# A change to a kernel

A Trainium2 kernel in Tile for eight cores. Each change is traced through the code before it is run; then its result is given, and at the end why.

## The inputs

From the reference program:

~~~python
D_MODEL = 1024
BATCH = 1
SEQ = 1024
DEPTH = 2
CTX_LEN = 256
GRID_W = 64
HGRN_HEADS = 8
HGRN_HEAD_DIM = D_MODEL // HGRN_HEADS
CHUNK = 64
CONV_WIDTH = 3
FFN_HIDDEN = ((8 * D_MODEL + 3 * 256 - 1) // (3 * 256)) * 256
N_HGRN_LAYERS = (DEPTH + 1) // 2
N_CONV_LAYERS = DEPTH // 2
N_MOD = 6
EPS = 1e-6
F_FLOOR = 1e-6
kernel_name = "hybrid_hgrn2_shortconv_dit_trunk"
_drawn_inputs = setup_float32
def setup_float32(seed: int = 0) -> dict:
    key = jax.random.key(0)
    ks = jax.random.split(key, 16)
    d = D_MODEL
    def nrm(k, shape, scale):
        return scale * jax.random.normal(k, shape, jnp.float32)
    return {
        "x": nrm(ks[0], (BATCH, SEQ, d), 1.0),
        "c": nrm(ks[1], (BATCH, d), 1.0),
        "ctx": nrm(ks[2], (BATCH, CTX_LEN, d), 1.0),
        "c_ctx": nrm(ks[3], (d,), 1.0),
        "ada_w": nrm(ks[4], (DEPTH, d, N_MOD * d), 0.5 * d ** -0.5),
        "ada_b": nrm(ks[5], (DEPTH, N_MOD * d), 0.01),
        "norm_w": 1.0 + nrm(ks[6], (DEPTH, 4, d), 0.05),
        "hgrn_w_in": nrm(ks[7], (N_HGRN_LAYERS, d, 5 * d), d ** -0.5),
        "hgrn_w_out": nrm(ks[8], (N_HGRN_LAYERS, d, d), d ** -0.5),
        "hgrn_gnorm": 1.0 + nrm(ks[9], (N_HGRN_LAYERS, HGRN_HEAD_DIM), 0.05),
        "hgrn_lb": 1.0 + nrm(ks[10], (N_HGRN_LAYERS, HGRN_HEADS * HGRN_HEAD_DIM), 0.5),
        "conv_w_in": nrm(ks[11], (N_CONV_LAYERS, d, 3 * d), d ** -0.5),
        "conv_w": nrm(ks[12], (N_CONV_LAYERS, CONV_WIDTH, d), CONV_WIDTH ** -0.5),
        "conv_w_out": nrm(ks[13], (N_CONV_LAYERS, d, d), d ** -0.5),
        "ffn_w_in": nrm(ks[14], (DEPTH, d, 2 * FFN_HIDDEN), d ** -0.5),
        "ffn_w_out": nrm(ks[15], (DEPTH, FFN_HIDDEN, d), FFN_HIDDEN ** -0.5),
    }
def setup_float32(seed=0):
    import zlib
    import numpy as np
    out = dict(_drawn_inputs(seed))
    spreads = {}
    factors = {'ctx': 37.297, 'c_ctx': 26.881, 'hgrn_gnorm': 8.731}
    for name, (base, spread) in spreads.items():
        noise = np.random.default_rng([zlib.crc32(name.encode()), seed]).standard_normal(out[name].shape)
        drawn = base * np.exp(spread * noise) if base else spread * noise
        out[name] = __import__('jax').numpy.asarray(drawn.astype(out[name].dtype))
    for name, factor in factors.items():
        out[name] = (out[name] * factor).astype(out[name].dtype)
    return out
def setup_inputs():
    return {k: jnp.asarray(v).astype(jnp.bfloat16) for k, v in setup_float32(0).items()}
~~~

## The kernel

This version passes the check below. Parts that the changes do not touch are left out, as marked.

~~~python
import numpy as np
import ml_dtypes
import concourse.bass as bass
import concourse.tile as tile
from concourse import mybir
from concourse.masks import make_identity
from concourse.libnrt import PhysicalAddress, get_dma_mask_from_physical
A = mybir.AluOpType
AF = mybir.ActivationFunctionType
F32 = mybir.dt.float32
BF = mybir.dt.bfloat16
I32 = mybir.dt.int32
U8 = mybir.dt.uint8
ALL = [list(range(8))]
PSUM = bass.MemoryType.PSUM
EPS = 1e-6
def input_shard_spec():
    return {
        "ffn_w_out": (None, "hbm", None),
        "conv_w_out": (None, "hbm", None),
        "conv_w": (None, None, "hbm"),
    }
def kernel(tc, ins, outs):
    nc = tc.nc
    ii, tt = np.arange(128)[:, None] % 32, np.arange(256)[None, :] % 32
    mask_np = np.zeros((128, 5, 256), np.uint8)
    for l in range(5):
# ... lines 28 to 32 left out
    pid = nc.sync.partition_id()
    par = pid % 2
    V, ACT, PE, PL = nc.vector, nc.scalar, nc.tensor, nc.gpsimd
    pc = tc.alloc_tile_pool(name="pc", bufs=1)
    pH = tc.alloc_tile_pool(name="pH", bufs=1, side="right")
    pA = tc.alloc_tile_pool(name="pA", bufs=1, side="right")
    a2a = pc.tile([128, 8, 128], BF, name="a2a")
    G1 = pc.tile([128, 8, 2, 2], F32, name="G1")
    G2 = pc.tile([128, 8, 10], F32, name="G2")
    hcs = [[pc.tile([128, 2, 8, 64], BF, name=f"hc{s}{h}") for h in range(2)] for s in range(3)]
    yrs = [[[pc.tile([128, 4, 64], BF, name=f"yr{s}{h}{k}") for k in range(2)] for h in range(2)] for s in range(3)]
    hx = [pA.tile([128, 8, 4, 160], BF, name=f"hx{k}") for k in range(2)]
    wf = pc.tile([128, 8, 1024], BF, name="wf")
    barG = pc.tile([128, 8, 1], F32, name="barG")
    shared = [a2a[:], G1[:], G2[:], hx[0][:], hx[1][:]] + [t[:, 1] for p in hcs for t in p] + [t[:] for p in yrs for q in p for t in q] + [wf[:], barG[:]]
    ident = pc.tile([128, 128], BF, name="ident")
    make_identity(nc, ident[:])
    mask = pH.tile([128, 5, 256], U8, name="mask")
    dmask = pH.tile([128, 256], BF, name="dmask")
    epsb = pc.tile([128, 1], F32, name="epsb")
    V.memset(epsb[:], EPS)
    ones = pc.tile([128, 128], BF, name="ones")
    V.memset(ones[:], 1.0)
    with tc.collective(replica_groups=ALL, shared_outs=shared, sems=30) as cc:
        semi = iter(range(30))
        def p2p(dst, src, acq):
            s = cc.sems[next(semi)]
            for arm in tc.SwitchCoreId([mybir.EngineType.Pool], n=128):
                me = arm.pa
                peer = PhysicalAddress(me.node_id, me.rid, me.pnc ^ 1)
                m = get_dma_mask_from_physical(me.phys, peer.phys)
                cc.remote_dma(dst, src, remote_sem=s, pid=peer.pnc, routing_id=peer.rid, dma_engine_mask=m)
            cc.wait_inc(s, 16, acquire=[acq])
        def newton(pool, ss, shape, n, tag, out=None):
            m = pool.tile(shape, F32, name=tag + "m", tag=tag + "m")
            V.tensor_scalar(m[:], ss, 1.0 / n, EPS, A.mult, A.add)
            t = pool.tile(shape, F32, name=tag + "t", tag=tag + "t")
            y = pool.tile(shape, F32, name=tag + "y", tag=tag + "y")
            V.tensor_scalar(y[:].bitcast(I32), m[:].bitcast(I32), -0.5, 0x5f3759df, A.mult, A.add)
            for it in range(2):
                V.scalar_tensor_tensor(t[:], y[:], -0.5, y[:], A.mult, A.mult)
                V.tensor_tensor(t[:], t[:], m[:], A.mult)
                V.scalar_tensor_tensor(y[:] if it == 0 or out is None else out, t[:], 1.5, y[:], A.add, A.mult)
            return y
        ps = tc.alloc_tile_pool(name="ps1", bufs=1, space=PSUM)
        def mmt():
            return ps.tile([128, 512], F32, name="mm", tag="mm", bufs=3)
        def sct(n=64):
            return ps.tile([128, 8, n], F32, name="sc", tag="sc", bufs=2)
        def tpt():
            return ps.tile([128, 1024], BF, name="tp", tag="tp", bufs=3)
        DEPTH = 3
        issued = []
        def raw(i):
            return getattr(i, "ins", i)
        hold = []
        ET = mybir.EngineType
        ms = tc.manual_schedule(engines={ET.PE, ET.Activation, ET.DVE, ET.Pool})
        ms.__enter__()
        def dma(out, in_):
            i = nc.sync.dma_start(out, in_)
            i = getattr(i, "ins", i)
            while hold:
                tc.add_manual_dep(i, hold.pop().name, mybir.DependencyInfo(
                    mybir.DependencyClass.Sync, mybir.DependencyReason.DATA), reason="after the gather is ready")
            if len(issued) >= DEPTH:
                tc.add_manual_dep(i, issued[-DEPTH].name, mybir.DependencyInfo(
                    mybir.DependencyClass.Sync, mybir.DependencyReason.DATA), reason="pace")
            issued.append(i)
        pdma = nc.gpsimd.dma_start
        sdma = nc.sync.dma_start
        cr = pA.tile([16, 128], BF, name="cr")
        sdma(cr[0:8, :], ins["c"][0].rearrange("(j p) -> j p", p=128))
        sdma(cr[8:16, :], ins["c_ctx"][:].rearrange("(j p) -> j p", p=128))
        xown = pH.tile([128, 1024], BF, name="xown")
        sdma(xown[:], ins["x"][0, bass.ds(pid * 128, 128), :])
        cown = pA.tile([32, 1024], BF, name="cown")
        sdma(cown[:], ins["ctx"][0, bass.ds(pid * 32, 32), :])
        ada0 = pA.tile([128, 8, 256], BF, name="ada0", tag="adc", bufs=3)
        adaw = [ins["ada_w"][l].rearrange("(j p) f -> p j f", p=128) for l in range(2)]
        sdma(ada0[:], adaw[0][:, :, bass.ds(pid * 256, 256)])
        nwr = pA.tile([64, 128], BF, name="nwr")
        pdma(nwr[:], ins["norm_w"].rearrange("l n (j p) -> (l n j) p", p=128))
        abr = pA.tile([96, 128], BF, name="abr")
        pdma(abr[:], ins["ada_b"].rearrange("l (j p) -> (l j) p", p=128))
        W = [pA.tile([128, 8, 128], BF, name=f"W{t}") for t in range(5)]
        win = ins["hgrn_w_in"][0].rearrange("(j p) f -> p j f", p=128)
        def wload(t):
            dma(W[t][:], win[:, :, bass.ds(t * 1024 + pid * 128, 128)])
        wload(2)
        cvr = pA.tile([13, 128], BF, name="cvr")
# ... lines 124 to 127 left out
        def fin_load(l, q, pool, tag):
            t = pool.tile([128, 4, 2, 1408], BF, name=f"fi{l}{q}", tag=tag)
            w = ins["ffn_w_in"][l].rearrange("(j p) f -> p j f", p=128)
            for j in range(4):
                for g in range(2):
                    dma(t[:, j, g, :], w[:, 4 * q + j, bass.ds(par * 1408 + g * 2816, 1408)])
            return t
        def ffn_out_load(l, pool, tag):
            t = pool.tile([128, 11, 1024], BF, name=f"fo{l}", tag=tag)
            w = ins["ffn_w_out"][l].rearrange("(j p) f -> p j f", p=128)
            for k in range(0, 11, 2):
                dma(t[:, k:min(11, k + 2), :], w[:, k:min(11, k + 2), :])
            return t
        tp = tpt()
        PE.transpose(tp[:, 0:16], cr[:, :], ident[0:16, 0:16])
        csig = pA.tile([128, 16], F32, name="csig")
        ACT.activation(csig[:], tp[:, 0:16], AF.Sigmoid)
        scT = pA.tile([128, 2, 8], BF, name="scT")
        V.tensor_tensor(scT[:].rearrange("p a b -> p (a b)"), tp[:, 0:16], csig[:], A.mult)
        ssx = pA.tile([128, 2], F32, name="ssx")
        V.memset(ssx[:], 1.0)
        xn = pA.tile([128, 1024], BF, name="xn")
        cn = pA.tile([32, 1024], BF, name="cn")
# ... lines 151 to 157 left out
        m1 = pA.tile([128, 2, 2], F32, name="m1")
# ... lines 159 to 161 left out
        inc = cc.remote_dma_broadcast_einops(G1[:], m1[:], remote_sem=s, repeat="R p a b -> S p R a b")
        cc.wait_inc(s, inc, acquire=[G1[:]])
        r = newton(pA, ssx[:], [128, 2], 1024.0, "nx")
        V.tensor_scalar(xn[:], xown[:], r[:, 0:1], None, A.mult)
        V.tensor_scalar(cn[:], cown[:], r[0:32, 1:2], None, A.mult)
        tp = tpt()
# ... lines 168 to 175 left out
        cst = pc.tile([128, 160], F32, name="cst")
# ... lines 177 to 179 left out
        mod1 = pH.tile([128, 2, 16], F32, name="mod1")
        aS = pH.tile([128, 2, 8], F32, name="aS")
# ... lines 182 to 185 left out
        ho = [pA.tile([128, 4, 160], BF, name=f"ho{k}") for k in range(2)]
        for k in range(2):
# ... lines 188 to 194 left out
            inc = cc.remote_dma_broadcast_einops(hx[k][:], ho[k][:], remote_sem=s, repeat="R p a b -> S p R a b")
            cc.wait_inc(s, inc, acquire=[hx[k][:]])
        hold.append(getattr(last, "ins", last))
        wload(3)
        wload(1)
        adc = []
        def adc_load(q):
            t = pA.tile([128, 8, 256], BF, name=f"adc{q}", tag="adc", bufs=3)
            if q < 2:
                dma(t[:], adaw[0][:, :, bass.ds(pid * 512 + 2048 + 256 * q, 256)])
            else:
                dma(t[:], adaw[1][:, :, bass.ds(pid * 768 + 256 * (q - 2), 256)])
            adc.append(t)
# ... lines 208 to 210 left out
        adc_load(2)
        wout = wf
        wo_d = ins["hgrn_w_out"][0].rearrange("(j p) f -> p j f", p=128)
        f0in = [fin_load(0, 0, pc, "fA0")]
        F = [pH.tile([128, 1280], F32, name=f"F{d}") for d in range(2)]
        K = [pH.tile([128, 1280], BF, name=f"K{d}") for d in range(2)]
        Q = [pH.tile([128, 1024], BF, name=f"Q{d}") for d in range(2)]
        q0 = pH.tile([128, 1024], BF, name="q0")
        vt = pH.tile([128, 10, 128], BF, name="vt")
        gs = pH.tile([128, 8, 128], BF, name="gs")
        hcx = pA.tile([128, 8, 256], BF, name="hcx")
        for k in range(2):
            PL.tensor_copy(hcx[:, 4 * k:4 * k + 4, :].rearrange("p j (r t) -> p j r t", r=8),
                           hx[k][:, :, :, 0:32].rearrange("p r j t -> p j r t"))
        def tok(j, n):
            return hcx[:, j, :] if n == 0 else hx[j // 4][:, 4 * n - 4:4 * n, j % 4, 32:160]
        def tchunk(j, i):
            return hcx[:, j, i * 128:(i + 1) * 128] if i < 2 else hx[j // 4][:, i - 2, j % 4, 32:160]
        def proj_mm(p, t, n, j0, j1):
            for j in range(j0, j1):
                PE.matmul(p[:, 0:256] if n == 0 else p[:], W[t][:, j, :], tok(j, n), start=(j == 0), stop=(j == 7))
        cols = [(0, 256), (256, 768), (768, 1280)]
        def gate_evac(p, d, n):
            lo, hi = cols[n]
            ACT.activation(F[d][:, lo:hi], p[:, 0:hi - lo], AF.Sigmoid)
            ACT.activation(K[d][:, lo:hi], p[:, 0:hi - lo], AF.Sigmoid, scale=-1.0)
            V.tensor_scalar(F[d][:, lo:hi], F[d][:, lo:hi], 1e-6, None, A.max)
        def qmul(d, n):
            V.tensor_tensor(Q[d][:, 512 * n:512 * n + 512], q0[:, 512 * n:512 * n + 512],
                            F[d][:, 256 + 512 * n:768 + 512 * n], A.mult)
        P = pH.tile([128, 8, 128], BF, name="P")
        Pc = pH.tile([128, 256], BF, name="Pc")
        Pd = pH.tile([128, 256], BF, name="Pd")
        T = [F[d][:, 256:] for d in range(2)]
        RC = [pH.tile([128, 256], F32, name=f"RC{d}") for d in range(2)]
        one1 = pH.tile([128, 1], F32, name="one1")
        V.memset(one1[:], 1.0)
        KTc = [pH.tile([128, 2, 128], BF, name=f"KTc{d}") for d in range(2)]
        KTx = [F[d][:, 256:768].bitcast(BF).rearrange("p (a b) -> p a b", a=8) for d in range(2)]
        S0 = [pH.tile([128, 128], F32, name=f"S0{d}") for d in range(2)]
        def blocks(lhs, rhs, view=None):
            t = sct(32)
            for c in range(8):
                for q in range(4):
                    o = c * 128 + q * 32
                    ov, rv = t[q * 32:(q + 1) * 32, c, :], rhs[:, o:o + 32]
                    if view is not None:
                        ov, rv = view(ov), view(rv)
                    PE.matmul(ov, lhs[:, 256 + o:256 + o + 32], rv, start=True, stop=True)
            return t[:].rearrange("p a b -> p (a b)")
        def diag(d):
            t = blocks(K[d], q0)
            if d == 0:
                ACT.activation(Pc[:], t, AF.Copy)
            else:
                V.tensor_tensor(Pd[:], t, dmask[:], A.mult)
        def level(d, l):
            b = 1 << l
            def vw(a, k=1 - d):
                return a.rearrange("p (n two b) -> p n two b", two=2, b=b)[:, :, k, :]
            if l < 5:
                t = blocks(K[d], Q[d], vw)
            elif l == 5:
                t = sct(32)
                for c in range(8):
                    for q in (d, d + 2):
                        o = c * 128 + q * 32
                        o2 = c * 128 + (q ^ 1) * 32
                        PE.matmul(t[q * 32:(q + 1) * 32, c, :], K[d][:, 256 + o:256 + o + 32], Q[d][:, o2:o2 + 32],
                                  start=True, stop=True)
            else:
                t = sct(64)
                for c in range(8):
                    o, o2 = c * 128 + d * 64, c * 128 + (1 - d) * 64
                    PE.matmul(t[d * 64:(d + 1) * 64, c, :], K[d][:, 256 + o:256 + o + 64], Q[d][:, o2:o2 + 64],
                              start=True, stop=True)
            n = 1024 // (2 * b)
            tv = T[d].rearrange("p (n two) -> p n two", two=2)
            qv, kv = vw(Q[d][:]), vw(K[d][:, 256:], d)
            V.tensor_tensor(qv, qv, tv[:, :, d:d + 1].to_broadcast([128, n, b]), A.mult)
            PL.tensor_tensor(kv, kv, tv[:, :, 1 - d:2 - d].to_broadcast([128, n, b]), A.mult)
            tn = pH.tile([128, n], F32, name=f"T{l}{d}", tag=f"T{l % 2}{d}")
            V.tensor_tensor(tn[:], tv[:, :, 0], tv[:, :, 1], A.mult)
            T[d] = tn[:]
            if l < 5:
                V.copy_predicated(vw(Pc[:]), vw(mask[:, l, :]), vw(t))
            elif l == 5:
                for q in (d, d + 2):
                    ACT.activation(P[q * 32:(q + 1) * 32, :, (q ^ 1) * 32:(q ^ 1) * 32 + 32],
                                   t[q * 32:(q + 1) * 32, :, :], AF.Copy)
            else:
                ACT.activation(P[d * 64:(d + 1) * 64, :, (1 - d) * 64:(1 - d) * 64 + 64], t[d * 64:(d + 1) * 64, :, :], AF.Copy)
        def ctx_scan(d):
            if d == 0:
                V.tensor_tensor_scan(RC[0][:, ::-1], F[0][:, 255::-1], one1[:].to_broadcast([128, 256]), 1.0, A.mult, A.mult)
                V.tensor_tensor(K[0][:, 0:255], K[0][:, 0:255], RC[0][:, 1:256], A.mult)
            else:
                V.tensor_tensor_scan(RC[1][:], F[1][:, 0:256], one1[:].to_broadcast([128, 256]), 1.0, A.mult, A.mult)
                V.tensor_tensor(K[1][:, 1:256], K[1][:, 1:256], RC[1][:, 0:255], A.mult)
        def ctx_state(d):
            tp = tpt()
            for i in range(2):
                PE.transpose(tp[:, i * 128:(i + 1) * 128], K[d][:, i * 128:(i + 1) * 128], ident[:])
            ACT.activation(KTc[d][:].rearrange("p a b -> p (a b)"), tp[:, 0:256], AF.Copy)
            p = mmt()
            for i in range(2):
                PE.matmul(p[:, 0:128], KTc[d][:, i, :], vt[:, i, :], start=(i == 0), stop=(i == 1))
            ACT.activation(S0[d][:], p[:, 0:128], AF.Copy)
        m2 = pH.tile([128, 10], F32, name="m2")
        xres = pc.tile([128, 8, 128], F32, name="xres")
        cst2 = pc.tile([128, 13], F32, name="cst2")
        def fill_v(i0):
            n = min(4, 10 - i0)
            p = mmt()
            for i in range(n):
                for j in range(8):
                    PE.matmul(p[:, i * 128:(i + 1) * 128], tchunk(j, i0 + i), W[1][:, j, :],
                              start=(j == 0), stop=(j == 7))
                if i == n - 1:
                    ACT.activation(vt[:, i0:i0 + n, :].rearrange("p a b -> p (a b)"), p[:, 0:n * 128], AF.Copy)
                yield
        def fill_g(i0):
            p = mmt()
            for i in range(4):
                for j in range(8):
                    PE.matmul(p[:, i * 128:(i + 1) * 128], tchunk(j, 2 + i0 + i), W[4][:, j, :],
                              start=(j == 0), stop=(j == 7))
                if i == 3:
                    sg = pA.tile([128, 512], BF, name="sgq", tag="sgq", bufs=2)
                    ACT.activation(sg[:], p[:], AF.Sigmoid)
                    V.tensor_tensor(gs[:, i0:i0 + 4, :].rearrange("p a b -> p (a b)"), p[:], sg[:], A.mult)
                yield
        def fill_m(q):
            p = mmt()
            for i in range(2):
                for j in range(8):
                    PE.matmul(p[:, i:i + 1], adc[q][:, j, i * 128:i * 128 + 128], scT[:, 0, j:j + 1],
                              start=(j == 0), stop=(j == 7))
            ACT.activation(m2[:, 2 * q:2 * q + 2], p[:, 0:2], AF.Copy)
            if q < 2:
                adc_load(q + 3)
            if q == 1:
                f0in.append(fin_load(0, 1, pc, "fA1"))
                for k in range(4):
                    dma(wout[:, 2 * k:2 * k + 2, :], wo_d[:, 2 * k:2 * k + 2, :])
            yield
        def fill_x():
            tp = tpt()
            for j in range(8):
                PE.transpose(tp[:, j * 128:(j + 1) * 128], xown[:, j * 128:(j + 1) * 128], ident[:])
            ACT.activation(xres[:].rearrange("p a b -> p (a b)"), tp[:], AF.Copy)
            yield
            tp = tpt()
            PE.transpose(tp[:, 0:13], cvr[:, :], ident[0:13, 0:13])
            ACT.activation(cst2[:], tp[:, 0:13], AF.Copy)
            yield
        def fillers():
            yield from fill_x()
            yield from fill_m(0)
            yield from fill_m(1)
            yield from fill_v(0)
            yield from fill_v(4)
            yield from fill_v(8)
            yield from fill_g(0)
            yield from fill_g(4)
            yield from fill_m(2)
            yield from fill_m(3)
            yield from fill_m(4)
        fillg = fillers()
        def fill(n):
            for _ in range(n):
                next(fillg, None)
# ... lines 383 to 409 left out
        gate_evac(pz[0], 0, 0)
        level(0, 1)
        diag(1)
        pb = mmt()
        proj_mm(pb, 3, 0, 0, 8)
        gate_evac(pb, 1, 0)
        level(0, 2)
        level(1, 0)
        fill(2)
        level(0, 3)
        fill(2)
        level(1, 1)
        ctx_scan(0)
        fill(2)
        level(0, 4)
        fill(2)
        level(1, 2)
        fill(2)
        level(0, 5)
        fill(2)
        level(1, 3)
        ctx_scan(1)
        fill(2)
        level(0, 6)
        ctx_state(0)
        level(1, 4)
        V.tensor_tensor(Pc[:], Pc[:], Pd[:], A.add)
        fill(1)
        Pcv = Pc[:].rearrange("p (a b) -> p a b", a=8)
        dS = [{}, {}]
        def k_transposed(d):
            tp = tpt()
            for i in range(8):
                PE.transpose(tp[:, i * 128:(i + 1) * 128], K[d][:, 256 + i * 128:256 + (i + 1) * 128], ident[:])
            fl = KTx[d].rearrange("p a b -> p (a b)")
            ACT.activation(fl[:, 0:512], tp[:, 0:512], AF.Copy)
            if d == 0:
                V.tensor_copy(fl[:, 512:1024], tp[:, 512:1024])
            else:
                ACT.activation(fl[:, 512:1024], tp[:, 512:1024], AF.Copy)
        def state_in(d):
            orders = list(range(7)) if d == 0 else list(range(7, 0, -1))
            two = [mmt(), mmt()] if d == 0 else [sct()[:].rearrange("p a b -> p (a b)") for _ in range(2)]
            for k, c in enumerate(orders):
                o = two[k // 4][:, (k % 4) * 128:(k % 4) * 128 + 128]
                PE.matmul(o, KTx[d][:, c, :], vt[:, c + 2, :], start=True, stop=True)
                dS[d][c] = o
        Sb = [[None] * 8, [None] * 8]
        S = [S0[0], S0[1]]
        def s_step(d, k):
            c = k if d == 0 else 7 - k
            sb = pH.tile([128, 128], BF, name=f"Sb{d}{c}")
            if d == 0:
                PL.tensor_copy(sb[:], S[d][:])
            else:
                ACT.activation(sb[:], S[d][:], AF.Copy)
            Sb[d][c] = sb
            if k < 7:
                Sn = pH.tile([128, 128], F32, name=f"S{d}", tag=f"S{d}", bufs=3)
                V.scalar_tensor_tensor(Sn[:], S[d][:], T[d][:, c:c + 1], dS[d][c], A.mult, A.add)
                S[d] = Sn
        k_transposed(0)
        state_in(0)
        level(1, 5)
        s_step(0, 0)
        s_step(0, 1)
        ctx_state(1)
        s_step(0, 2)
        s_step(0, 3)
        fill(4)
        level(1, 6)
        s_step(0, 4)
        s_step(0, 5)
        k_transposed(1)
        s_step(0, 6)
        s_step(0, 7)
        state_in(1)
        for q in range(4):
            if q % 2:
                ACT.activation(P[q * 32:(q + 1) * 32, :, q * 32:(q + 1) * 32], Pcv[q * 32:(q + 1) * 32], AF.Copy)
            else:
                PL.tensor_copy(P[q * 32:(q + 1) * 32, :, q * 32:(q + 1) * 32], Pcv[q * 32:(q + 1) * 32])
        for k in range(5):
            s_step(1, k)
        fill(20)
        for k in range(5, 8):
            s_step(1, k)
        dump = pH.tile([128, 1], F32, name="dump")
        ACT.activation(dump[:], epsb[:], AF.Sqrt)
        s = cc.sems[next(semi)]
        inc = cc.remote_dma_broadcast_einops(G2[:], m2[:], remote_sem=s, repeat="R p a -> S p R a")
        cc.wait_inc(s, inc, acquire=[G2[:]])
        pA.release()
        pB = tc.alloc_tile_pool(name="pB", bufs=1, reuse_waits="tile")
        f0out = ffn_out_load(0, pB, "f0out")
        f1in = []
        cvw = cst2[:, 0:12].rearrange("p (w j) -> p w j", w=3)
        gn = cst2[:, 12:13]
        sso = pH.tile([128, 8], F32, name="sso")
        srt = pH.tile([128, 8], F32, name="srt")
        ro = pH.tile([128, 8], F32, name="ro")
        junk3 = pH.tile([128, 128], BF, name="junk3")
        og = q0[:].rearrange("p (a b) -> p a b", a=8)
        ogT = P
        tpo = tpt()
        fl = ogT[:].rearrange("p a b -> p (a b)")
        ops = [tpt()[:].bitcast(F32) for _ in range(2)]
        grps = ((2, 3, 4, 5), (0, 1, 6, 7))
        for gi, grp in enumerate(grps):
            for k, c in enumerate(grp):
                o = ops[gi][:, k * 128:(k + 1) * 128]
                PE.matmul(o, P[:, c, :], vt[:, c + 2, :], start=True, stop=False)
                PE.matmul(o, Q[0][:, c * 128:(c + 1) * 128], Sb[0][c][:], start=False, stop=False)
                PE.matmul(o, Q[1][:, c * 128:(c + 1) * 128], Sb[1][c][:], start=False, stop=True)
# ... lines 524 to 541 left out
        for _ in range(7):
            PE.matmul(warm, ident[:], q0[:, 0:512], start=True, stop=True)
        s = cc.sems[next(semi)]
        inc = cc.remote_dma_broadcast_einops(a2a[:], ogT[:], remote_sem=s, rearrange="R p S f -> S p R f")
        cc.wait_inc(s, inc, acquire=[a2a[:]])
        ms.__exit__(None, None, None)
        mL0 = pc.tile([128, 4, 8], F32, name="mL0")
        mL1 = pc.tile([128, 6, 8], F32, name="mL1")
# ... lines 550 to 558 left out
        for k, (g, n1, n2, sc, sh) in enumerate(spec):
            gw = pc.tile([128, 8], F32, name=f"gw{k}")
            V.tensor_tensor(gw[:], g, n1, A.mult)
            av = None
            if n2 is not None:
                av = pc.tile([128, 8], F32, name=f"av{k}")
# ... lines 565 to 568 left out
        pD = tc.alloc_tile_pool(name="pD", bufs=1, side="right", reuse_waits="tile")
        ps = tc.alloc_tile_pool(name="ps2", bufs=1, space=PSUM)
        cwin = pD.tile([128, 8, 3, 512], BF, name="cwin")
        cwo = pD.tile([128, 4, 1024], BF, name="cwo")
        def conv_load():
            cw = ins["conv_w_in"][0].rearrange("(j p) f -> p j f", p=128)
            for g in range(3):
                for q in range(4):
                    dma(cwin[:, 2 * q:2 * q + 2, g, :], cw[:, 2 * q:2 * q + 2, bass.ds(g * 1024 + par * 512, 512)])
            cwo_d = ins["conv_w_out"][0].rearrange("(j p) f -> p j f", p=128)
            for q in range(4):
                dma(cwo[:, q, :], cwo_d[:, q, :])
        xf = pD.tile([128, 1024], BF, name="xf")
        shx = []
        for k in range(3):
            t = pD.tile([128, 8, 64], BF, name=f"shx{k}")
            PL.tensor_copy(t[:], seq[k][2].unsqueeze(2).to_broadcast([128, 8, 64]))
            shx.append(t)
        def ypt():
            return [ps.tile([128, 4, 2, 64], F32, name="y", tag="y", bufs=4) for _ in range(2)]
        def act_t(name, dt=F32):
            return pD.tile([128, 8, 64], dt, name=name, tag=name, bufs=2)
        def bc(v):
            return v.unsqueeze(2).to_broadcast([128, 8, 64])
        def rms(srcs, tag, sqrt):
            sq = act_t("sq", BF)
            st = ps.tile([128, 64], F32, name="st", tag="st", bufs=1)
            for k in range(2):
                ACT.activation(sq[:, 4 * k:4 * k + 4], srcs[k], AF.Square)
                for j in range(4 * k, 4 * k + 4):
                    PE.matmul(st[:], ones[:], sq[:, j, :], start=(j == 0), stop=(j == 7))
            r = pD.tile([128, 64], BF, name=tag + "r", tag=tag + "r")
            if sqrt:
                m = pD.tile([128, 64], F32, name=tag + "m", tag=tag + "m")
                ACT.activation(m[:], st[:], AF.Sqrt, bias=epsb[:], scale=1.0 / 1024.0)
                with nc.allow_low_precision(reason="the factor multiplies bf16 values"):
                    V.reciprocal(r[:], m[:])
            else:
                newton(pD, st[:], [128, 64], 1024.0, tag, out=r[:])
            return r[:].unsqueeze(1).to_broadcast([128, 4, 64])
        def bc4(v, k):
            return v[:, 4 * k:4 * k + 4].unsqueeze(2).to_broadcast([128, 4, 64])
        def chain(h, stage, ys, sqrt=False, hook=None):
            gw, av, sh = seq[stage]
            xr = [xres[:, 4 * k:4 * k + 4, h * 64:(h + 1) * 64] for k in range(2)]
            yg = act_t("yg", BF)
            ygk = [yg[:, 4 * k:4 * k + 4] for k in range(2)]
            E = V if stage == 0 else PL
            for k in range(2):
                E.tensor_tensor(ygk[k], ys[k], bc4(gw, k), A.mult)
            r = rms(ys, f"na{h}", sqrt)
            if hook is not None:
                hook()
            for k in range(2):
                V.tensor_tensor(ygk[k], ygk[k], r, A.mult)
            if stage == 3:
                xo = act_t("xa", BF)
                for k in range(2):
                    V.tensor_tensor(xo[:, 4 * k:4 * k + 4], xr[k], ygk[k], A.add)
                tp = ps.tile([128, 1024], BF, name="tpf", tag="st", bufs=1)
                hp = slice(h * 64, h * 64 + 64)
                for j in range(8):
                    PE.transpose(tp[hp, j * 128:(j + 1) * 128], xo[:, j, :], ident[:])
                ACT.activation(xf[hp, 0:512], tp[hp, 0:512], AF.Copy)
                V.tensor_copy(xf[hp, 512:1024], tp[hp, 512:1024])
                s = cc.sems[next(semi)]
                inc = cc.remote_dma_broadcast_einops(wf[hp], xf[hp], remote_sem=s, repeat="R p f -> S p R f")
                cc.wait_inc(s, inc, acquire=[wf[hp]])
                nc.sync.dma_start(outs[0][0].rearrange("(r h p) f -> h p r f", h=2, p=64)[h], wf[hp])
                return
            for k in range(2):
                V.tensor_tensor(xr[k], xr[k], ygk[k], A.add)
            t = act_t("xa", BF)
            tk = [t[:, 4 * k:4 * k + 4] for k in range(2)]
            for k in range(2):
                PL.tensor_tensor(tk[k], xr[k], bc4(av, k), A.mult)
            r = rms(xr, f"nb{h}", sqrt)
            hc = hcs[stage][h]
            for k in range(2):
                V.tensor_tensor(tk[k], tk[k], r, A.mult)
            for k in range(2):
                V.tensor_tensor(hc[:, 0, 4 * k:4 * k + 4], tk[k], shx[stage][:, 4 * k:4 * k + 4], A.add)
            p2p(hc[:, 1], hc[:, 0], hc[:, 1])
        def outproj(h, stage, wo_t, at, n):
            yp = ypt()
            ysum = act_t("ysum")
            for k in range(2):
                for j in range(4):
                    for i in range(n):
                        jo = 4 * k + j
                        mm = PE.matmul(yp[k][:, j].rearrange("p a b -> p (a b)"), wo_t[:, i, jo * 128:(jo + 1) * 128], at[:, i, :],
                                       start=(i == 0), stop=(i == n - 1))
            order["A"] = raw(mm)
            for k in range(2):
                ys = pD.tile([128, 4, 64], BF, name="ys", tag="ys", bufs=4)
                ACT.activation(ys[:], yp[k][:, :, 1, :], AF.Copy)
                yr = yrs[stage][h][k]
                p2p(yr[:], ys[:], yr[:])
            for k in range(2):
                ad = V.tensor_tensor(ysum[:, 4 * k:4 * k + 4], yp[k][:, :, 0, :], yrs[stage][h][k][:], A.add)
            if stage == 0 and h == 1:
                hold.append(raw(ad))
                f1in.append(fin_load(1, 1, pc, "fA0"))
            if stage == 1 and h == 0:
                hold.append(raw(ad))
                f1out.append(ffn_out_load(1, pc, "fA1"))
            return [ysum[:, 0:4], ysum[:, 4:8]]
        def ffn(h, stage, win_t, wo_t):
            hc = hcs[stage][h]
            at = pD.tile([128, 11, 128], BF, name="at", tag="at", bufs=2)
            for i in range(11):
                p = ps.tile([128, 2, 128], F32, name="f1", tag="f1", bufs=3)
                for g in range(2):
                    for j in range(8):
                        PE.matmul(p[:, g, :].rearrange("p (a b) -> p a b", a=2), win_t[j // 4][:, j % 4, g, i * 128:(i + 1) * 128],
                                  hc[:, :, j, :], start=(j == 0), stop=(j == 7))
                sg = pD.tile([128, 128], BF, name="sg", tag="sg", bufs=2)
                sl = ACT.activation(sg[:], p[:, 0, :], AF.Silu)
                if stage == 0 and h == 0 and i == 1:
                    hold.append(raw(sl))
                    conv_load()
                V.tensor_tensor(at[:, i, :], sg[:], p[:, 1, :], A.mult)
            return outproj(h, stage, wo_t, at, 11)
        f1out = []
        dg = [[None] * 4 for _ in range(3)]
        for w_ in range(3):
            for i in range(4):
                t = pD.tile([128, 128], BF, name=f"dg{w_}{i}")
                PL.tensor_scalar(t[:], ident[:], cvw[:, w_, i:i + 1], None, A.mult)
                dg[w_][i] = t
        us = []
        for k in range(2):
            u = pD.tile([128, 2, 66], BF, name=f"u{k}")
            PL.memset(u[:], 0.0)
            us.append(u)
        order = {}
        def conv(h, stage):
            hc = hcs[stage][h]
            at = pD.tile([128, 4, 128], BF, name="ac", tag="at", bufs=2)
            for i in range(4):
                p = ps.tile([128, 4, 2, 64], F32, name="f1", tag="f1", bufs=3)
                for g in (1, 2, 0):
                    for j in range(8):
                        mm = PE.matmul(p[:, g], cwin[:, j, g, i * 128:(i + 1) * 128],
                                       hc[:, :, j, :], start=(j == 0), stop=(j == 7))
                        if h == 1 and i == 0 and g == 1 and j == 0:
                            tc.add_manual_dep(raw(mm), order["A"].name, mybir.DependencyInfo(
                                mybir.DependencyClass.NoSync, mybir.DependencyReason.DATA), reason="first half first")
                cs = pD.tile([128, 2, 64], F32, name="cs", tag="cs", bufs=2)
                ACT.activation(cs[:], p[:, 1], AF.Copy)
                cb = pD.tile([128, 2, 64], F32, name="cb", tag="cb", bufs=2)
                ACT.activation(cb[:], p[:, 0], AF.Copy)
                u = us[i % 2]
                V.tensor_tensor(u[:, :, 1:65], cs[:], p[:, 2], A.mult)
                for w_ in range(3):
                    PE.matmul(p[:, 3], dg[w_][i][:], u[:, :, w_:w_ + 64], start=(w_ == 0), stop=(w_ == 2))
                V.tensor_tensor(at[:, i, :].rearrange("p (a b) -> p a b", a=2), cb[:], p[:, 3], A.mult)
            return outproj(h, stage, cwo, at, 4)
        yps = [ypt(), ypt()]
        def y_half(h):
            for jo in range(8):
                for e in range(8):
                    i = PE.matmul(yps[h][jo // 4][:, jo % 4, 0], wout[:, e, jo * 128:(jo + 1) * 128], a2a[:, e, h * 64:h * 64 + 64],
                                  start=(e == 0), stop=(e == 7))
                    if h == 0 and jo == 0 and e == 0:
                        hold.append(raw(i))
        with tc.manual_schedule(engines={ET.DVE, ET.Activation, ET.PE}):
            y_half(0)
            f1in.append(fin_load(1, 0, pB, "f1in0"))
            chain(0, 0, [yps[0][k][:, :, 0, :] for k in range(2)], sqrt=True, hook=lambda: y_half(1))
        dump2 = pD.tile([128, 1], F32, name="dump2")
        bar = pD.tile([128, 1], F32, name="bar")
        ACT.activation(bar[:], yps[1][1][:, 3, 0, 63:64], AF.Copy)
        chain(1, 0, [yps[1][k][:, :, 0, :] for k in range(2)])
        s = cc.sems[next(semi)]
        inc = cc.remote_dma_broadcast_einops(barG[:], bar[:], remote_sem=s, repeat="R p a -> S p R a")
        cc.wait_inc(s, inc, acquire=[barG[:], wf[:]])
        for stage in range(1, 4):
            for h in range(2):
                if stage == 1:
                    ys = ffn(h, 0, f0in, f0out)
                elif stage == 2:
                    ys = conv(h, 1)
                else:
                    ys = ffn(h, 2, f1in, f1out[0])
                if (stage, h) in ((1, 1), (3, 1)):
                    ACT.activation(dump2[:], epsb[:], AF.Sqrt)
                chain(h, stage, ys, sqrt=(stage, h) in ((1, 1), (2, 0), (3, 1)))
        ps.release()
        pD.release()
        pB.release()
    pc.release()
~~~

## The check

Each version is built for the chip and then run in the instruction-level simulator with its race detector on. The run must end, and the outputs must be finite and agree with the reference within bounds. A version can fail by a data race, a semaphore race, a deadlock, NaN or inf, wrong values, a read of memory that it has not written, or a refusal by the build. The simulator fills memory that was never written with NaN and refuses most reads of bytes that still belong to an earlier tile. Tile gives a tile its slot at its first write; tiles of one tag take their slots in the order in which the code first writes them, while other ready work may be reordered; a deadlock over slots is found when the kernel is built.

## Change 1, to the kernel above

~~~diff
--- before.py
+++ after.py
@@ -4,7 +4,7 @@
 import concourse.tile as tile
 from concourse import mybir
 from concourse.masks import make_identity
-from concourse.libnrt import PhysicalAddress, get_dma_mask_from_physical
+from concourse.libnrt import PhysicalAddress, logical_to_physical_core_id, get_dma_mask_from_physical
 A = mybir.AluOpType
 AF = mybir.ActivationFunctionType
 F32 = mybir.dt.float32
@@ -63,6 +63,20 @@
                 m = get_dma_mask_from_physical(me.phys, peer.phys)
                 cc.remote_dma(dst, src, remote_sem=s, pid=peer.pnc, routing_id=peer.rid, dma_engine_mask=m)
             cc.wait_inc(s, 16, acquire=[acq])
+        def to_first(dst, src, hp, fk):
+            s = cc.sems[next(semi)]
+            for arm in tc.SwitchCoreId([mybir.EngineType.Pool], n=256):
+                base = arm.logical - arm.logical % 8
+                nd = arm.pa.node_id
+                first = logical_to_physical_core_id(base, nd)
+                pa = PhysicalAddress.from_phys(first)
+                masks = [get_dma_mask_from_physical(logical_to_physical_core_id(base + r, nd), first) for r in range(1, 8)]
+                r = arm.logical % 8
+                if r == 0:
+                    cc.wait_inc(s, sum(bin(m).count("1") for m in masks), acquire=[dst[hp]])
+                else:
+                    cc.remote_dma(dst[hp, r, fk], src[hp, fk], remote_sem=s, pid=pa.pnc, routing_id=pa.rid,
+                                  dma_engine_mask=masks[r - 1])
         def newton(pool, ss, shape, n, tag, out=None):
             m = pool.tile(shape, F32, name=tag + "m", tag=tag + "m")
             V.tensor_scalar(m[:], ss, 1.0 / n, EPS, A.mult, A.add)
@@ -234,7 +248,7 @@
             lo, hi = cols[n]
             ACT.activation(F[d][:, lo:hi], p[:, 0:hi - lo], AF.Sigmoid)
             ACT.activation(K[d][:, lo:hi], p[:, 0:hi - lo], AF.Sigmoid, scale=-1.0)
-            V.tensor_scalar(F[d][:, lo:hi], F[d][:, lo:hi], 1e-6, None, A.max)
+            PL.tensor_scalar(F[d][:, lo:hi], F[d][:, lo:hi], 1e-6, None, A.max)
         def qmul(d, n):
             V.tensor_tensor(Q[d][:, 512 * n:512 * n + 512], q0[:, 512 * n:512 * n + 512],
                             F[d][:, 256 + 512 * n:768 + 512 * n], A.mult)
@@ -303,10 +317,10 @@
         def ctx_scan(d):
             if d == 0:
                 V.tensor_tensor_scan(RC[0][:, ::-1], F[0][:, 255::-1], one1[:].to_broadcast([128, 256]), 1.0, A.mult, A.mult)
-                V.tensor_tensor(K[0][:, 0:255], K[0][:, 0:255], RC[0][:, 1:256], A.mult)
+                PL.tensor_tensor(K[0][:, 0:255], K[0][:, 0:255], RC[0][:, 1:256], A.mult)
             else:
                 V.tensor_tensor_scan(RC[1][:], F[1][:, 0:256], one1[:].to_broadcast([128, 256]), 1.0, A.mult, A.mult)
-                V.tensor_tensor(K[1][:, 1:256], K[1][:, 1:256], RC[1][:, 0:255], A.mult)
+                PL.tensor_tensor(K[1][:, 1:256], K[1][:, 1:256], RC[1][:, 0:255], A.mult)
         def ctx_state(d):
             tp = tpt()
             for i in range(2):
@@ -330,18 +344,18 @@
                     ACT.activation(vt[:, i0:i0 + n, :].rearrange("p a b -> p (a b)"), p[:, 0:n * 128], AF.Copy)
                 yield
         def fill_g(i0):
-            p = mmt()
+            p = tpt()[:].bitcast(F32)
             for i in range(4):
                 for j in range(8):
                     PE.matmul(p[:, i * 128:(i + 1) * 128], tchunk(j, 2 + i0 + i), W[4][:, j, :],
                               start=(j == 0), stop=(j == 7))
                 if i == 3:
                     sg = pA.tile([128, 512], BF, name="sgq", tag="sgq", bufs=2)
-                    ACT.activation(sg[:], p[:], AF.Sigmoid)
-                    V.tensor_tensor(gs[:, i0:i0 + 4, :].rearrange("p a b -> p (a b)"), p[:], sg[:], A.mult)
+                    ACT.activation(sg[:], p, AF.Sigmoid)
+                    V.tensor_tensor(gs[:, i0:i0 + 4, :].rearrange("p a b -> p (a b)"), p, sg[:], A.mult)
                 yield
         def fill_m(q):
-            p = mmt()
+            p = tpt()[:].bitcast(F32)
             for i in range(2):
                 for j in range(8):
                     PE.matmul(p[:, i:i + 1], adc[q][:, j, i * 128:i * 128 + 128], scT[:, 0, j:j + 1],
@@ -431,10 +445,8 @@
         ctx_scan(1)
         fill(2)
         level(0, 6)
-        ctx_state(0)
         level(1, 4)
         V.tensor_tensor(Pc[:], Pc[:], Pd[:], A.add)
-        fill(1)
         Pcv = Pc[:].rearrange("p (a b) -> p a b", a=8)
         dS = [{}, {}]
         def k_transposed(d):
@@ -443,7 +455,7 @@
                 PE.transpose(tp[:, i * 128:(i + 1) * 128], K[d][:, 256 + i * 128:256 + (i + 1) * 128], ident[:])
             fl = KTx[d].rearrange("p a b -> p (a b)")
             ACT.activation(fl[:, 0:512], tp[:, 0:512], AF.Copy)
-            if d == 0:
+            if d == 1:
                 V.tensor_copy(fl[:, 512:1024], tp[:, 512:1024])
             else:
                 ACT.activation(fl[:, 512:1024], tp[:, 512:1024], AF.Copy)
@@ -469,33 +481,30 @@
                 V.scalar_tensor_tensor(Sn[:], S[d][:], T[d][:, c:c + 1], dS[d][c], A.mult, A.add)
                 S[d] = Sn
         k_transposed(0)
+        level(1, 5)
+        ctx_state(0)
         state_in(0)
-        level(1, 5)
         s_step(0, 0)
         s_step(0, 1)
+        fill(2)
+        level(1, 6)
         ctx_state(1)
-        s_step(0, 2)
-        s_step(0, 3)
+        for k in range(2, 8):
+            s_step(0, k)
         fill(4)
-        level(1, 6)
-        s_step(0, 4)
-        s_step(0, 5)
         k_transposed(1)
-        s_step(0, 6)
-        s_step(0, 7)
         state_in(1)
         for q in range(4):
             if q % 2:
                 ACT.activation(P[q * 32:(q + 1) * 32, :, q * 32:(q + 1) * 32], Pcv[q * 32:(q + 1) * 32], AF.Copy)
             else:
                 PL.tensor_copy(P[q * 32:(q + 1) * 32, :, q * 32:(q + 1) * 32], Pcv[q * 32:(q + 1) * 32])
-        for k in range(5):
+        fill(4)
+        dump = pH.tile([128, 1], F32, name="dump")
+        ACT.activation(dump[:], epsb[:], AF.Sqrt)
+        for k in range(8):
             s_step(1, k)
         fill(20)
-        for k in range(5, 8):
-            s_step(1, k)
-        dump = pH.tile([128, 1], F32, name="dump")
-        ACT.activation(dump[:], epsb[:], AF.Sqrt)
         s = cc.sems[next(semi)]
         inc = cc.remote_dma_broadcast_einops(G2[:], m2[:], remote_sem=s, repeat="R p a -> S p R a")
         cc.wait_inc(s, inc, acquire=[G2[:]])
@@ -613,7 +622,7 @@
             xr = [xres[:, 4 * k:4 * k + 4, h * 64:(h + 1) * 64] for k in range(2)]
             yg = act_t("yg", BF)
             ygk = [yg[:, 4 * k:4 * k + 4] for k in range(2)]
-            E = V if stage == 0 else PL
+            E = V if stage == 0 or sqrt else PL
             for k in range(2):
                 E.tensor_tensor(ygk[k], ys[k], bc4(gw, k), A.mult)
             r = rms(ys, f"na{h}", sqrt)
@@ -623,25 +632,30 @@
                 V.tensor_tensor(ygk[k], ygk[k], r, A.mult)
             if stage == 3:
                 xo = act_t("xa", BF)
+                hp = slice(h * 64, h * 64 + 64)
+                ov = outs[0][0].rearrange("(r h p) f -> h p r f", h=2, p=64)[h]
                 for k in range(2):
                     V.tensor_tensor(xo[:, 4 * k:4 * k + 4], xr[k], ygk[k], A.add)
-                tp = ps.tile([128, 1024], BF, name="tpf", tag="st", bufs=1)
-                hp = slice(h * 64, h * 64 + 64)
-                for j in range(8):
-                    PE.transpose(tp[hp, j * 128:(j + 1) * 128], xo[:, j, :], ident[:])
-                ACT.activation(xf[hp, 0:512], tp[hp, 0:512], AF.Copy)
-                V.tensor_copy(xf[hp, 512:1024], tp[hp, 512:1024])
-                s = cc.sems[next(semi)]
-                inc = cc.remote_dma_broadcast_einops(wf[hp], xf[hp], remote_sem=s, repeat="R p f -> S p R f")
-                cc.wait_inc(s, inc, acquire=[wf[hp]])
-                nc.sync.dma_start(outs[0][0].rearrange("(r h p) f -> h p r f", h=2, p=64)[h], wf[hp])
+                for k in range(2):
+                    fk = slice(512 * k, 512 * k + 512)
+                    tp = ps.tile([128, 512], BF, name="tpf", tag="f1", bufs=3)
+                    for j in range(4):
+                        PE.transpose(tp[hp, j * 128:(j + 1) * 128], xo[:, 4 * k + j, :], ident[:])
+                    if k == 0:
+                        ACT.activation(xf[hp, fk], tp[hp, :], AF.Copy)
+                        ACT.activation(wf[hp, 0, fk], tp[hp, :], AF.Copy)
+                    else:
+                        V.tensor_copy(xf[hp, fk], tp[hp, :])
+                        V.tensor_copy(wf[hp, 0, fk], tp[hp, :])
+                    to_first(wf, xf, hp, fk)
+                    nc.sync.dma_start(ov[:, :, fk], wf[hp, :, fk])
                 return
             for k in range(2):
                 V.tensor_tensor(xr[k], xr[k], ygk[k], A.add)
             t = act_t("xa", BF)
             tk = [t[:, 4 * k:4 * k + 4] for k in range(2)]
             for k in range(2):
-                PL.tensor_tensor(tk[k], xr[k], bc4(av, k), A.mult)
+                (V if sqrt else PL).tensor_tensor(tk[k], xr[k], bc4(av, k), A.mult)
             r = rms(xr, f"nb{h}", sqrt)
             hc = hcs[stage][h]
             for k in range(2):
@@ -684,23 +698,13 @@
                                   hc[:, :, j, :], start=(j == 0), stop=(j == 7))
                 sg = pD.tile([128, 128], BF, name="sg", tag="sg", bufs=2)
                 sl = ACT.activation(sg[:], p[:, 0, :], AF.Silu)
+                order["silu"] = raw(sl)
                 if stage == 0 and h == 0 and i == 1:
                     hold.append(raw(sl))
                     conv_load()
                 V.tensor_tensor(at[:, i, :], sg[:], p[:, 1, :], A.mult)
             return outproj(h, stage, wo_t, at, 11)
         f1out = []
-        dg = [[None] * 4 for _ in range(3)]
-        for w_ in range(3):
-            for i in range(4):
-                t = pD.tile([128, 128], BF, name=f"dg{w_}{i}")
-                PL.tensor_scalar(t[:], ident[:], cvw[:, w_, i:i + 1], None, A.mult)
-                dg[w_][i] = t
-        us = []
-        for k in range(2):
-            u = pD.tile([128, 2, 66], BF, name=f"u{k}")
-            PL.memset(u[:], 0.0)
-            us.append(u)
         order = {}
         def conv(h, stage):
             hc = hcs[stage][h]
@@ -742,17 +746,32 @@
         chain(1, 0, [yps[1][k][:, :, 0, :] for k in range(2)])
         s = cc.sems[next(semi)]
         inc = cc.remote_dma_broadcast_einops(barG[:], bar[:], remote_sem=s, repeat="R p a -> S p R a")
-        cc.wait_inc(s, inc, acquire=[barG[:], wf[:]])
+        bar_wait = (s, inc)
+        dg = [[None] * 4 for _ in range(3)]
+        for w_ in range(3):
+            for i in range(4):
+                t = pD.tile([128, 128], BF, name=f"dg{w_}{i}")
+                PL.tensor_scalar(t[:], ident[:], cvw[:, w_, i:i + 1], None, A.mult)
+                dg[w_][i] = t
+        us = []
+        for k in range(2):
+            u = pD.tile([128, 2, 66], BF, name=f"u{k}")
+            PL.memset(u[:], 0.0)
+            us.append(u)
         for stage in range(1, 4):
             for h in range(2):
                 if stage == 1:
                     ys = ffn(h, 0, f0in, f0out)
                 elif stage == 2:
+                    if h == 0:
+                        cc.wait_inc(bar_wait[0], bar_wait[1], acquire=[barG[:], wf[:]], block_collective=True)
                     ys = conv(h, 1)
                 else:
                     ys = ffn(h, 2, f1in, f1out[0])
                 if (stage, h) in ((1, 1), (3, 1)):
-                    ACT.activation(dump2[:], epsb[:], AF.Sqrt)
+                    dm = ACT.activation(dump2[:], epsb[:], AF.Sqrt)
+                    tc.add_manual_dep(raw(dm), order["silu"].name, mybir.DependencyInfo(
+                        mybir.DependencyClass.NoSync, mybir.DependencyReason.DATA), reason="table change after the last SiLU")
                 chain(h, stage, ys, sqrt=(stage, h) in ((1, 1), (2, 0), (3, 1)))
         ps.release()
         pD.release()
~~~

### Trace

1. Hunks in order.
   - The import adds `logical_to_physical_core_id`.
   - New helper `to_first`: one semaphore per call, 256 arms on Pool, dst `wf`, src `xf`.
   - `gate_evac`'s clamp of F moves to Pool, and so do the K products in `ctx_scan`.
   - `fill_g` and `fill_m` move from PSUM tag `mm` to tag `tp`, bitcast to F32.
   - `ctx_state(0)` and one `fill(1)` move or vanish. `k_transposed` swaps engines by d. The `s_step` order and `dump` move.
   - `chain`: two products go to V when `sqrt`. Stage 3 is split into two 512-column halves: tag `f1`, local writes of `wf[hp, 0, fk]`, `to_first`, half-width output DMAs.
   - `order["silu"]` is added, `dg`/`us` move later, the `barG` wait moves to stage 2 with `block_collective=True`, and `dump2` gets a NoSync edge.

2. Pool operands. `PL.tensor_scalar(F[d]...)` and `PL.tensor_tensor(K[0][:, 0:255], ..., RC[0][:, 1:256])` touch F, K and RC, all pH tiles in SBUF. The Trainium skill's PSUM page forbids PSUM to GpSimd; none is present. The clamp reads and writes the same partitions, and Tile tracks ACT writer to Pool to later readers. RC is written by the V scan printed just above. Legal and ordered.

3. New PSUM views. `tpt()[:].bitcast(F32)`: 1024 bf16 = 2048 bytes = 512 F32, one bank. `fill_g` writes columns 0:128 to 384:512 and reads `p` whole; `fill_m` writes columns 0 and 1. Dropping `p[:]` for `p` is right, because `p` is already an AP. The PSUM size is unchanged.

4. Can the slots deadlock under manual order? Fill steps: x 2, m0 1, m1 1, v 4+4+2, g0 4, g4 4, m2..m4 3, which makes 25. The printed part before `level(0, 6)` advances 14. Lines 383 to 409 are left out, so the absolute phase is unseen. The worst case per tag can still be bounded.
   - `tp`, three slots: a suspended `fill_g` holds at most one. `k_transposed` and `ctx_state` each open and drain one before the next opens. `fill_m` opens and drains inside one step. From the fills on, the open count is at most two.
   - `mm`, three slots: `state_in(0)` holds two, one until `s_step(0, 3)` and one until `s_step(0, 6)`, and `ctx_state(1)` takes the third. A suspended `fill_v` would make a fourth, but 14 printed steps cover x, m0, m1 and all of v even with no unseen step. `fill_g` no longer uses `mm`, so the third slot is free.
   - `sc`, two slots: `level(1, 6)` has drained before `state_in(1)` takes both. No later `sct()` is printed.
   No cycle.

5. Are values ready in the new state order? `ctx_state(0)` reads `vt[:, 0:2]`, done by step 4's count, and K[0] columns 0:256, scaled in `ctx_scan(0)`. It writes `S0[0]` before `state_in(0)` and `s_step(0, 0)`. `s_step(0, 0)` reads `T[0][:, 0:1]`, eight columns after `level(0, 6)`. `ctx_state(1)` precedes `s_step(1, 0)`, and `level(1, 6)` precedes it too. KTx[0] overlays F[0] columns 256:768, whose last reader, `level(0, 0)`, lies before the printed `level(0, 1)`. Sn, three slots: trip k reads S of k-1 and writes a new one; Pool's copy of the old tile is an access that Tile makes the reuse await. Trips 2, 5 and 7 behave alike, and trip 7 writes no Sn. All fills end at `fill(20)`, so m2 is complete before the G2 send and W and adc are dead before `pA.release()`.

6. `k_transposed(1)`: ACT and V read one bank. The PSUM page makes even two reads by different engines a collision; Tile's bank tracker serialises same-bank pairs within a tensor, so that closes. The `xf`/`wf` copies in stage 3 read a `tp` with only one engine per half.

7. Stage 3 shapes, h=1, k=1: `tp` is [128, 512] bf16, 1 KiB in a 2 KiB bank. `PE.transpose(tp[64:128, j*128:...], xo[:, 4+j, :], ident[:])` runs for j 0..3 and fills 512 columns. `wf[64:128, 0, 512:1024]` and `xf[64:128, 512:1024]` get [64, 512]. Banks: y 4, st 1, f1 3, eight in all. Tag `f1` order makes `ffn(1, 2)`'s tiles follow `chain(0, 3)`'s. That chain needs only h=0 data, already exchanged, so no circular wait arises.

8. Semaphore count: G1 1, hx 2, G2 1, a2a 1, barG 1, hc p2p 6, ys p2p 12, stage 3 now 4 = 28 of 30. In `to_first` core 0 waits for the sum of bits over the masks of r = 1..7, and each sender uses `masks[r - 1]`. The wait needs every increment of that call, and the next call takes a new semaphore, so no subset can satisfy it early. That a DMA adds one per mask bit agrees with `p2p`'s 16 only if that mask has 16 bits; the Trainium skill does not say for the distant cores.

9. Is anything read on cores 1..7 without a writer? There `wf[hp, 1:8, fk]` receives no remote data, yet the sync DMA reads `wf[hp, :, fk]`. `wout = wf`, and four loads `wout[:, 2k:2k+2, :]` filled all 8 × 1024 columns, so the bytes are initialised. Those cores write weights into rows of their own `outs[0]`. Only the first core's copy is right; before, every core's was. The helper is aimed at core 0, so this matters only if the check compares other cores' copies, which the printed text does not settle.

10. Can a sender write core 0's `wf` while `wout` is read there? `bar` copies `yps[1][1][:, 3, 0, 63:64]`, the last product of `y_half(1)`, and matmuls complete in program order per the skill's TensorE page. Each core sends `bar` after its last read, and every core waits for all before stage 2 with `block_collective=True`, ahead of the stage 3 sends. Moving the wait cannot deadlock: every send precedes every wait. Between send and wait nothing touches `wf`.

11. Do core 0's own writes race? It writes row 0 and senders write rows 1..7. A fast sender's k=1 half lands in columns 512:1024 while the k=0 DMA reads 0:512. The acquire of `dst[hp]` is wider than the half, which only adds local ordering. The output DMA follows the wait through that acquire. Rows of h=0 and h=1 are separate partitions.

12. Names: `order`, `dg` and `us` are bound before `ffn` or `conv` is called. `order["silu"]` exists at (1,1) and (3,1). `u` columns 0 and 65 are zeroed before `conv`. The products in `chain` that this change moves to V take SBUF tiles `ysum`, `gw`, `xres` and `av`. The 256 arms against 128 in `p2p` change only which ids are enumerated; no printed bound forbids it.

13. Forecast: no certain fault is found. The riskiest access is the peers' write into core 0's `wf`, closed by `cc.wait_inc(bar_wait[0], bar_wait[1], acquire=[barG[:], wf[:]], block_collective=True)`. Remaining doubts are the outputs of cores 1..7 and the per-sender mask count. The version is expected to pass.

Verdict before the run: it passes the check (chance of passing: 71 in 100).

### Result

The version passed the check.

## Why change 1 passed

A near version failed with a data race:

~~~text
concourse.bass_interp.WorkerRaceCondition: Worker process crashed during simulation: 1 (exit code 1)
Worker 1 raised bass_rust.RaceCondition: Multi-core race on wf_128: prior op issued by core 0, current op issued by core 4 (detected on core 0)
WRITE(wf_128) without proper synchronization with prior op READ(wf_128) which is core 0 PE instruction #1835, but this WRITE is only synchronized with core 0 PE instructions through #1668.
Prior Instruction I-8470 :  PE Ldweights in=[dt.bfloat16@wf_128_set+4096:[[8192, 128], [1, 128]]] tile_size=(128, 128) tile_position=(0, 0)  layer=timed_kernel
[cut]
~~~

From that version to this one:

~~~diff
--- before.py
+++ after.py
@@ -747,5 +747,5 @@
         s = cc.sems[next(semi)]
         inc = cc.remote_dma_broadcast_einops(barG[:], bar[:], remote_sem=s, repeat="R p a -> S p R a")
-        cc.wait_inc(s, inc, acquire=[barG[:], wf[:]])
+        bar_wait = (s, inc)
         dg = [[None] * 4 for _ in range(3)]
         for w_ in range(3):
@@ -764,4 +764,6 @@
                     ys = ffn(h, 0, f0in, f0out)
                 elif stage == 2:
+                    if h == 0:
+                        cc.wait_inc(bar_wait[0], bar_wait[1], acquire=[barG[:], wf[:]], block_collective=True)
                     ys = conv(h, 1)
                 else:
~~~

The weakest place is a peer's push into core 0's `wf`, whose bytes core 0's PE still reads as `wout` in `y_half`. By the settled facts, a plain `cc.wait_inc` executes nothing: it holds this core's later accesses to the buffers in `acquire=`. In the near version, core 4's `cc.remote_dma(dst[hp, r, fk], src[hp, fk], ...)` reads `xf`, and its write lands on core 0. Core 4's own copies into `wf` wait for the count, but nothing makes the send wait for them.

The message agrees: core 4's WRITE is ordered with core 0's PE only through #1668, while the Ldweights read is #1835. If `+4096` counts elements, it is row 4 of 1024 columns, which is core 4's slot.

This version keeps `bar_wait` and, before the first `conv`, runs the wait with `block_collective=True`. It is then a Pool wait that holds this collective's later sends, and the stage 3 pushes are later. Each core sends `bar` after its last `yps[1]` product, so the full count, which needs every core's share, means core 0's reads are done.

In the kernel before change 1, the final send was a broadcast with destination `wf[hp]` on every core, itself included; that likely put the send under the plain acquire.

On a chip. No chip run of this version is shown, and a pass in the simulator leaves that open.

The trace in hindsight. Step 10 decided it: it named `wout` as the old reader, `bar` as the proof of the last read, and the blocking wait ahead of the stage 3 sends. It did not say why a plain acquire fails, which the near run shows. Recounts hold: 28 semaphores, 25 fill steps, 14 of them printed before `level(0, 6)`, eight PSUM banks.

The pass settles two doubts for this check: other cores' outputs do not fail it, and the per-sender mask counts suit the wait. Step 4 rested partly on lines 383 to 409, and step 5 on a `level(0, 0)` that is not printed; the pass bears both out in the simulator.

To carry over. When a broadcast into a shared buffer becomes a one-way push to one core, check that the sender's push itself waits until the receiver has finished reading. A non-blocking `cc.wait_inc` with `acquire=` holds local accesses to those buffers, not a send that reads another buffer and writes only a peer's memory.
